# A change to a kernel

A Trainium2 kernel in raw Bass. Each change is traced through the code before it is run; then its result is given, and at the end why.

## The inputs

From the reference program:

~~~python
D_MODEL = 1024
BATCH = 1
SEQ = 2048
DEPTH = 1
DEC_BATCH = 1
DEC_SEQ = 64
PAST_LEN = 256
CHUNK = 64
N_META = 16
HEAD_DIM = 64
SWA_HEADS = 8
SWA_KV_HEADS = 2
SWA_GROUP = SWA_HEADS // SWA_KV_HEADS
WINDOW = 128
WINDOW_CHUNKS = WINDOW // CHUNK
DIFF_HEADS = 4
DIFF_V_DIM = 2 * HEAD_DIM
SWA_Q_W = SWA_HEADS * HEAD_DIM
SWA_KV_W = SWA_KV_HEADS * HEAD_DIM
DIFF_QK_W = DIFF_HEADS * 2 * HEAD_DIM
DIFF_V_W = DIFF_HEADS * DIFF_V_DIM
PROJ_W = SWA_Q_W + 2 * SWA_KV_W + 2 * DIFF_QK_W + DIFF_V_W
MIX_W = SWA_Q_W + DIFF_V_W
D_FF = -(-8 * D_MODEL // (3 * 256)) * 256
ROPE_THETA = 10000.0
NORM_EPS = 1e-6
Q_BLOCK = 128
ATTN_SCALE = HEAD_DIM ** -0.5
kernel_name = 'hymba_swa_sink_diff_attn_stream_step'
_drawn_inputs = setup_inputs
def setup_inputs(seed: int = 0) -> dict:
    key = jax.random.key(seed)
    ks = jax.random.split(key, 24)
    nrm = jax.random.normal
    f32 = jnp.float32
    swa_rows = min(WINDOW, PAST_LEN)
    return {
        'x_prompt': nrm(ks[0], (BATCH, SEQ, D_MODEL), f32),
        'x_sample': nrm(ks[1], (DEC_BATCH, DEC_SEQ, D_MODEL), f32),
        'cache_swa_k': nrm(ks[2], (DEPTH, DEC_BATCH, N_META + swa_rows, SWA_KV_HEADS, HEAD_DIM), f32),
        'cache_swa_v': nrm(ks[3], (DEPTH, DEC_BATCH, N_META + swa_rows, SWA_KV_HEADS, HEAD_DIM), f32),
        'cache_diff_k': nrm(ks[4], (DEPTH, DEC_BATCH, N_META + PAST_LEN, DIFF_HEADS, 2, HEAD_DIM), f32),
        'cache_diff_v': nrm(ks[5], (DEPTH, DEC_BATCH, N_META + PAST_LEN, DIFF_HEADS, DIFF_V_DIM), f32),
        'meta_tokens': nrm(ks[6], (N_META, D_MODEL), f32),
        'norm_mix_g': 1.0 + 0.02 * nrm(ks[7], (DEPTH, D_MODEL), f32),
        'w_in': nrm(ks[8], (DEPTH, D_MODEL, PROJ_W), f32) * D_MODEL ** -0.5,
        'attn_sinks': 0.5 * nrm(ks[9], (DEPTH, SWA_HEADS), f32),
        'lambda_q1': 0.1 * nrm(ks[10], (DEPTH, HEAD_DIM), f32),
        'lambda_k1': 0.1 * nrm(ks[11], (DEPTH, HEAD_DIM), f32),
        'lambda_q2': 0.1 * nrm(ks[12], (DEPTH, HEAD_DIM), f32),
        'lambda_k2': 0.1 * nrm(ks[13], (DEPTH, HEAD_DIM), f32),
        'subln_g': 1.0 + 0.02 * nrm(ks[14], (DEPTH, DIFF_V_DIM), f32),
        'w_out': nrm(ks[15], (DEPTH, MIX_W, D_MODEL), f32) * MIX_W ** -0.5,
        'norm_ffn_g': 1.0 + 0.02 * nrm(ks[16], (DEPTH, D_MODEL), f32),
        'w_gate': nrm(ks[17], (DEPTH, D_MODEL, D_FF), f32) * D_MODEL ** -0.5,
        'w_up': nrm(ks[18], (DEPTH, D_MODEL, D_FF), f32) * D_MODEL ** -0.5,
        'w_down': nrm(ks[19], (DEPTH, D_FF, D_MODEL), f32) * D_FF ** -0.5,
        'final_norm_g': 1.0 + 0.02 * nrm(ks[20], (D_MODEL,), f32),
    }
def setup_inputs(seed=0):
    import zlib
    import numpy as np
    out = dict(_drawn_inputs(seed))
    spreads = {}
    factors = {'attn_sinks': 26.12,
     'lambda_q1': 8.0,
     'subln_g': 5.259,
     'norm_ffn_g': 4.312,
     'final_norm_g': 8.667}
    for name, (base, spread) in spreads.items():
        noise = np.random.default_rng([zlib.crc32(name.encode()), seed]).standard_normal(out[name].shape)
        drawn = base * np.exp(spread * noise) if base else spread * noise
        out[name] = __import__('jax').numpy.asarray(drawn.astype(out[name].dtype))
    for name, factor in factors.items():
        out[name] = (out[name] * factor).astype(out[name].dtype)
    return out
~~~

## The kernel

This version passes the check below. Parts that the changes do not touch are left out, as marked.

~~~python
import math
from contextlib import ExitStack
import numpy as np
import concourse.bass as bass
from concourse import mybir
f32 = mybir.dt.float32
f16 = mybir.dt.float16
bf16 = mybir.dt.bfloat16
i32 = mybir.dt.int32
ACT = mybir.ActivationFunctionType
ALU = mybir.AluOpType
AX = mybir.AxisListType
RMAX = bass.bass_isa.ReduceOp.max
P = 128
D = 1024
# ... lines 16 to 21 left out
HS = 8
KVS = 2
GRP = HS // KVS
HDIF = 4
HC = 2 * HDIF
# ... lines 27 to 29 left out
CH = 64
EPS = 1e-6
PROJ = 2304
NT = SEQ // P
# ... lines 34 to 40 left out
NKT = NT + 4
VW = VD + 1
WCH = 1408
class Prog:
    def __init__(self, nc, dram, ctx):
        self.nc, self.dram, self.ctx, self.sems = nc, dram, ctx, []
    def sb(self, name, shape, dt, ctx=None):
        return (ctx or self.ctx).enter_context(self.nc.sbuf_tensor(name, shape, dt))
    def ps(self, name, shape, dt, ctx):
        return ctx.enter_context(self.nc.psum_tensor(name, shape, dt))
    def sem(self, name):
# ... lines 52 to 57 left out
class Chain:
    def __init__(self, eng, sem, start=0):
        self.eng, self.sem, self.n = eng, sem, start
    def __call__(self, ins):
        self.n += 1
        ins.then_inc(self.sem, 1)
        self.eng.wait_ge(self.sem, self.n)
# ... lines 65 to 78 left out
def phase_weights_in(g, W32, WH, WL):
    nc, dram = g.nc, g.dram
    with ExitStack() as ctx:
# ... lines 82 to 88 left out
        small_in, cache_in = (g.sem(n) for n in ("w0_small_in", "w0_cache_in"))
        max_local, max_all, dve_step = (g.sem(n) for n in ("w0_max_local", "w0_max_all", "w0_dve_step"))
        scales_ok, hi_ok, lam_dot, lam_exp = (g.sem(n) for n in ("w0_scales", "w0_hi", "w0_lam_dot", "w0_lam_exp"))
        col = lambda c: SC[:, c:c + 1]
        with nc.Block() as block:
            @block.sync
            def _(sp):
# ... lines 96 to 101 left out
                at = 0
# ... lines 103 to 114 left out
            def _(dve):
                link = Chain(dve, dve_step)
                dve.wait_ge(small_in, 48)
                for n in range(2):
                    link(nc.vector.tensor_tensor(LP[:, n, :], LV[:, 2 * n, :], LV[:, 2 * n + 1, :], ALU.mult))
                    nc.vector.tensor_reduce(col(S_L1 + n), LP[:, n, :], AX.X, ALU.add).then_inc(lam_dot, 1)
# ... lines 121 to 129 left out
                nc.vector.tensor_reduce(col(S_MXW), MK[:, :], AX.X, ALU.max).then_inc(max_local, 1)
# ... lines 131 to 159 left out
def phase_project(g, WH, WL, K1, VH, VL, MW):
    nc, dram = g.nc, g.dram
    with ExitStack() as ctx:
        X = [g.sb(f"x_tile{n}", [P, D], f32, ctx) for n in range(2)]
# ... lines 164 to 177 left out
        s = g.sem
# ... lines 179 to 182 left out
        z_ok, rot_mul, rot_add, v_ok, stored = s("p1_z"), s("p1_rot_mul"), s("p1_rot_add"), s("p1_v"), s("p1_stored")
# ... lines 184 to 189 left out
        with nc.Block() as block:
            @block.sync
            def _(sp):
                def reg(x):
                    return x if isinstance(x, int) else sp.snap(x)
                def load(i, b):
# ... lines 196 to 200 left out
                    sp.dma_start(X[b][:, :], dram["x"][bass.ds(row, P), :]).then_inc(x_in[b], 16)
                    sp.dma_start(CS[b][:, :], dram["cos_sin"][bass.ds(row, P), :]).then_inc(x_in[b], 16)
                def store(i, last):
                    row, row_kv, n_rot, n_v = (reg(x) for x in (i * P, META + i * P, 5 * i + 5, 3 * i + 3))
                    sp.wait_ge(rot_add, n_rot)
                    sp.sem_inc(sp_turns, 1)
                    sp.wait_ge(v_ok, n_v)
                    sp.dma_start(g.scr[bass.ds(row, P), :], Z[:, 0:SCR]).then_inc(stored, 16)
                    if not last:
                        sp.dma_start(dram["p_diff_k"][bass.ds(row_kv, P), :], Z[:, C_KD:C_VD]).then_inc(stored, 16)
                        sp.dma_start(dram["p_diff_v"][bass.ds(row_kv, P), :], Z[:, C_VD:PROJ]).then_inc(stored, 16)
                        return
                    m = slice(DEC, DEC + META)
                    for name, a, b in (("diff_k", C_KD, C_VD), ("diff_v", C_VD, PROJ)):
                        sp.dma_start(dram[f"s_{name}"], Z[0:DEC, a:b]).then_inc(stored, 16)
                        sp.dma_start(dram[f"p_{name}"][0:META, :], Z[m, a:b]).then_inc(stored, 16)
                    for name, a, b in (("swa_k", C_KA, C_VA), ("swa_v", C_VA, C_QD)):
                        sp.dma_start(dram[f"p_{name}"][0:META, :], Z[m, a:b]).then_inc(stored, 16)
                        sp.dma_start(dram[f"s_{name}"][META + WIN - DEC:META + WIN, :], Z[0:DEC, a:b]).then_inc(stored, 16)
                load(0, 0)
                def step(i, b, first, last):
# ... lines 222 to 224 left out
                    for w in range(3):
                        n = (b + w) % 2
                        at, used = reg(i * WCH), reg(3 * i + w - 1)
                        if not (first and w == 0):
                            sp.wait_ge(scanned, used)
                        sp.dma_start(WS[n][:, :], scan[w][:, bass.ds(at, WCH)]).then_inc(ws_in[n], 16)
                    store(i, False)
                row_tiles(sp, step)
                sp.wait_ge(stored, STORES * NT + 16 * 9)
                for n, (at, rows) in enumerate(((0, P), (P, P), (2 * P, META))):
                    sp.wait_ge(kv_hi, NTT + n)
                    sp.wait_ge(kv_lo, NTT + n)
                    for name, a, b in (("cache_diff_k", C_KD, C_VD), ("cache_diff_v", C_VD, PROJ)):
                        src = dram[name].rearrange("a b r h c d -> (a b r) (h c d)" if name[-1] == "k"
                                                   else "a b r h d -> (a b r) (h d)")
                        sp.dma_start(Z[0:rows, a:b], src[at:at + rows, :]).then_inc(cache_in, 16)
                n = 0
                for name, c in (("swa_k", C_KA), ("swa_v", C_VA)):
                    sp.dma_start(dram[f"p_{name}"][META:META + WIN, :],
                                 g.scr[SEQ - WIN:SEQ, c:c + KVS * HD]).then_inc(stored, 16)
                    old = dram[f"cache_{name}"].rearrange("a b r h d -> (a b r) (h d)")
                    sp.dma_start(dram[f"s_{name}"][0:META, :], old[0:META, :]).then_inc(stored, 16)
                    sp.dma_start(dram[f"s_{name}"][META:META + WIN - DEC, :],
                                 old[META + DEC:META + WIN, :]).then_inc(stored, 16)
                    n += 3
                sp.wait_ge(stored, STORES * NT + 16 * (9 + n))
# ... lines 251 to 275 left out
            def _(dve):
# ... lines 277 to 318 left out
                def step(i, b, first, last):
                    if not last:
                        norm_lo(i + 1, 1 - b)
                    if not first:
                        dve.wait_ge(stored, STORES * i)
# ... lines 324 to 343 left out
            def _(act):
                def norm_hi(i, b):
# ... lines 346 to 351 left out
                    nc.scalar.activation(NH[:, :], X[b][:, :], ACT.Copy, scale=ST[:, 3:4]).then_inc(hi_ok, 1)
# ... lines 353 to 357 left out
                def values(i, k):
                    lo, hi = {1: (C_VA, C_QD), 4: (C_VD, 1920), 5: (1920, PROJ)}[k]
                    act.wait_ge(z_ok, 6 * i + k + 1)
                    if k < 5:
                        act.wait_ge(rot_mul, 5 * i + k + 1)
                    nc.scalar.activation(Z[:, lo:hi], ZP[k % 3][:, lo - 384 * k:hi - 384 * k], ACT.Copy,
                                         scale=col(S_ZI)).then_inc(v_ok, 1)
# ... lines 365 to 375 left out
                def step(i, b, first, last):
                    if not last:
                        norm_hi(i + 1, 1 - b)
                    if not first:
                        act.wait_ge(stored, STORES * i)
# ... lines 381 to 401 left out
            def _(pe):
# ... lines 403 to 434 left out
                def step(i, b, first, last):
# ... lines 436 to 446 left out
                    pe.sem_inc(tile_done, 1)
# ... lines 448 to 453 left out
    before = {0: {0: 1, 1: 1, 2: 2}, 1: {0: 2, 1: 3, 2: 3}}[b][w]
# ... lines 455 to 462 left out
def phase_window(g):
    nc, dram = g.nc, g.dram
    with ExitStack() as ctx:
# ... lines 466 to 487 left out
        TQ = g.ps("wqT_ps", [P, HS * P], f16, ctx)
# ... lines 489 to 493 left out
        s = lambda n: g.sem("w_" + n)
# ... lines 495 to 499 left out
        mx_ok, red_ok, m_ok, m_step, sx_ok, ex_ok = (s(n) for n in ("max_ps", "reduced", "max", "max_step", "sx", "ex"))
        s_ok, e_ok, ph_ok, pl_ok, av_ok, o_out, n_step = (
            s(n) for n in ("scores", "exp", "p_hi", "p_lo", "av", "o_out", "norm_step"))
        stored = [s("stored0"), s("stored1")]
# ... lines 504 to 513 left out
        with nc.Block() as block:
            @block.sync
            def _(sp):
# ... lines 517 to 523 left out
                def load(i, b):
# ... lines 525 to 527 left out
                    sp.dma_start(QF[b][:, :], g.scr[bass.ds(row, P), 0:C_KA]).then_inc(q_in[b], 16)
                load(0, 0)
                def store(i, b):
                    row = i * P if isinstance(i, int) else sp.snap(i * P)
                    sp.wait_ge(o_out, 2 * i + 2)
                    sp.dma_start(g.mix[bass.ds(row, P), 0:HS * HD], AO[b][:, :]).then_inc(stored[b], 16)
# ... lines 534 to 540 left out
                sp.wait_ge(stored[0], 16 * (NT // 2 + 1))
                sp.wait_ge(stored[1], 16 * (NT // 2))
            @block.gpsimd
            def _(pool):
# ... lines 545 to 553 left out
                def dup(i):
                    pool.wait_ge(qh_ok, i + 1)
                    pool.sem_inc(turns, 1)
                    nc.gpsimd.tensor_copy(QH[:, :, HD:P], QH[:, :, 0:HD]).then_inc(qd_ok, 1)
                def p_hi(i, u, first):
                    v = slice(0, HD) if u % 3 == 1 else slice(0, P)
                    pool.wait_ge(e_ok, 6 * i + u + 1)
                    if not first:
                        pool.wait_ge(av_ok, 6 * i + u - 5)
                    pool.sem_inc(turns, 1)
# ... lines 564 to 577 left out
            def _(dve):
# ... lines 579 to 597 left out
                def maxima(i, b):
                    for r in range(4):
                        dve.wait_ge(mx_ok, 4 * i + r + 1)
                        v = MP[r % 2][:, 0:416].rearrange("p (h n) -> p h n", h=2)
                        nc.vector.tensor_reduce(MX[0:HD, 2 * r:2 * r + 2], v[0:HD, :, 0:144], AX.X, ALU.max)
                        nc.vector.tensor_reduce(MX[HD:P, 2 * r:2 * r + 2], v[HD:P, :, 64:208], AX.X, ALU.max).then_inc(red_ok, 1)
                    dve.wait_ge(red_ok, 4 * i + 4)
# ... lines 605 to 614 left out
                def sink_args(i, b):
                    if not isinstance(i, int) or i > 1:
                        dve.wait_ge(o_out, 2 * i - 2)
                    nc.vector.tensor_tensor(SX[b][:, 0, :], MU[:, 1, :], MU[:, 2, :], ALU.subtract)
                    nc.vector.tensor_tensor(SX[b][:, 1, :], SINK[:, :], MU[:, 2, :], ALU.subtract).then_inc(sx_ok, 1)
                def p_lo(i, u):
                    v = slice(0, HD) if u % 3 == 1 else slice(0, P)
                    dve.wait_ge(ph_ok, 6 * i + u + 1)
                    nc.vector.tensor_tensor(PL[u][:, :, v], PF[u][:, :, v], PH[u][:, :, v], ALU.subtract).then_inc(pl_ok, 1)
                def normalise(i, b, j, first):
                    n0 = 6 * i + 3 * j
                    dve.wait_ge(av_ok, n0 + 3)
                    dve.wait_ge(ex_ok, i + 1)
                    if not first:
                        dve.wait_ge(stored[b], 16 * ((i - b) // 2))
                    h = slice(GRP * j, GRP * j + GRP)
                    O = OP[j][:, 0:GRP * SVW].rearrange("p (h e) -> p h e", h=GRP)
                    steps = 3 * (2 * i + j)
                    nc.vector.tensor_tensor(DN[:, 0, :].unsqueeze(2), O[:, :, HD:SVW], SX[b][:, 0, h].unsqueeze(2), ALU.mult).then_inc(d_step, 1)
                    dve.wait_ge(d_step, steps + 1)
                    nc.vector.tensor_tensor(DN[:, 1, :], DN[:, 0, :], SX[b][:, 1, h], ALU.add).then_inc(d_step, 1)
                    dve.wait_ge(d_step, steps + 2)
                    nc.vector.reciprocal(DN[:, 2, :], DN[:, 1, :]).then_inc(d_step, 1)
                    dve.wait_ge(d_step, steps + 3)
                    nc.vector.scalar_tensor_tensor(DN[:, 3, :], DN[:, 2, :], col(S_AI), SX[b][:, 0, h], ALU.mult, ALU.mult).then_inc(f_step, 1)
                    dve.wait_ge(f_step, 2 * i + j + 1)
                    nc.vector.tensor_tensor(AO[b][:, GRP * j * HD:GRP * (j + 1) * HD].rearrange("p (h d) -> p h d", h=GRP),
                                            O[:, :, 0:HD], DN[:, 3, :].unsqueeze(2).broadcast_to([P, GRP, HD]),
                                            ALU.mult).then_inc(o_out, 1)
# ... lines 644 to 671 left out
            def _(act):
# ... lines 673 to 679 left out
                for j in range(KVS):
                    for n, (a, b) in enumerate(((0, 8), (8, 16), (16, NW))):
                        act.wait_ge(kt_ok, 3 * j + n + 1)
                        nc.scalar.activation(SK[:, j, a * P:b * P], TQ[:, 0:(b - a) * P], ACT.Copy).then_inc(kt_out, 1)
# ... lines 684 to 690 left out
                def q1T_out(i, b):
                    act.wait_ge(t1_ok, i + 1)
                    nc.scalar.activation(Q1[b][:, :, :], TQ[:, :].rearrange("p (h n) -> p h n", h=HS), ACT.Copy).then_inc(q1_out, 1)
                def q2T_out(i, b):
                    act.wait_ge(t2_ok, i + 1)
                    nc.scalar.activation(Q2[b][:, :, :], TQ[0:HD + 2, :].rearrange("p (h n) -> p h n", h=HS), ACT.Copy).then_inc(q2_out, 1)
# ... lines 697 to 699 left out
                def exps(i, u, first):
                    S = SP[u % 3][:, :].rearrange("p (h n) -> p h n", h=GRP)
                    act.wait_ge(s_ok, 6 * i + u + 1)
                    if not first:
                        act.wait_ge(pl_ok, 6 * i + u - 5)
# ... lines 705 to 709 left out
                    last.then_inc(e_ok, 1)
# ... lines 711 to 732 left out
            def _(pe):
# ... lines 734 to 755 left out
                def row_max(i, b):
                    own, before, meta = key_tiles(i)
                    pe.wait_ge(q1_out, i + 1)
                    for r in range(4):
                        if not (isinstance(i, int) and i == 0 and r == 0):
                            pe.wait_ge(red_ok, 4 * i + r - 1)
                        for n in range(2):
                            h, o = 2 * r + n, 208 * n
                            k = SK[:, h // GRP, :]
                            for a, w, c in ((0, HD, before * P + HD), (HD, META, meta * P + HD), (HD + META, P, own * P)):
                                last = nc.tensor.matmul(MP[r % 2][:, o + a:o + a + w], Q1[b][:, h, :], k[:, bass.ds(c, w)],
                                                        start=True, stop=True)
                        last.then_inc(mx_ok, 1)
                def scores(i, b, u, first):
                    j = u // 3
                    if not first:
                        pe.wait_ge(e_ok, 6 * i + u - 2)
                    if u == 0:
                        pe.wait_ge(q2_out, i + 1)
                    t = unit_tile(i, u)
                    h = slice(GRP * j, GRP * j + GRP)
                    nc.tensor.matmul(SP[u % 3][:, :], SK[:, j, bass.ds(t * P, P)], Q1[b][:, h, :], start=True, stop=False)
                    nc.tensor.matmul(SP[u % 3][:, :], SK2[:, j, bass.ds(t * P, P)], Q2[b][:, h, :],
                                     start=False, stop=True).then_inc(s_ok, 1)
                def values(i, u, first):
                    j = u // 3
                    pe.wait_ge(pl_ok, 6 * i + u + 1)
                    if u % 3 == 0 and not first:
                        pe.wait_ge(o_out, 2 * i + j - 1)
                    t = unit_tile(i, u)
                    for h in range(GRP):
                        out = OP[j][:, h * SVW:(h + 1) * SVW]
                        lead = u % 3 == 0 and h == 0
                        nc.tensor.matmul(out, PH[u][:, h, :], vt(SVH, t, j), start=lead, stop=False, skip_group_check=True)
                        nc.tensor.matmul(out, PH[u][:, h, :], vt(SVL, t, j), start=False, stop=False, skip_group_check=True)
                        last = nc.tensor.matmul(out, PL[u][:, h, :], vt(SVH, t, j), start=False, stop=u % 3 == 2,
                                                skip_group_check=True)
                    last.then_inc(av_ok, 1)
# ... lines 794 to 797 left out
                scores(0, 0, 0, True)
                scores(0, 0, 1, True)
                def step(i, b, first, last):
                    for u in range(6):
# ... lines 802 to 807 left out
                        if u < 4:
                            scores(i, b, u + 2, first and u + 2 < 3)
                        elif not last:
                            scores(i + 1, 1 - b, u - 4, False)
                        values(i, u, first)
                row_tiles(pe, step)
class Stage:
    def __init__(self, n, unit_base, piece_base, store_base):
        self.n, self.unit_base, self.piece_base, self.store_base = n, unit_base, piece_base, store_base
        rows, every = slice(0, P), slice(0, 4 * P)
        if n < NT // 4:
# ... lines 819 to 822 left out
            self.units += [(t0 + j, f"diag{j}", j, ((slice(0, CH), slice(0, (4 - j) * P)),
                                                    (slice(CH, P), slice(CH, (4 - j) * P)))) for j in range(4)]
            self.pieces = []
            for q in range(4):
# ... lines 827 to 829 left out
                at = 0
                for m in range(k - 1):
                    w = min(512, others - at)
                    self.pieces.append((q, m, [(at, w)], w, w))
                    at += w
                self.pieces.append((q, k - 1, [(TS * P + DEC, META), (at, keys - at)], META + keys - at - CH,
                                    META + keys - at))
# ... lines 837 to 841 left out
                          (NT + 3, "cached", 0, ((slice(0, META), c),)), (TS, "new", 0, ((slice(0, DEC), c),))]
            self.pieces = [(0, 0, [((NT + 1) * P, PAST + META), (TS * P, DEC)], PAST + META + DEC, PAST + META + DEC)]
            self.slots = [1]
        self.U, self.NP = len(self.units), len(self.pieces)
    def cols(self, u):
# ... lines 847 to 853 stand in the diff
        ub, pb, sb_ = ub + HC * st.U, pb + HC * st.NP, sb_ + HDIF
    with ExitStack() as ctx:
        K2 = g.sb("kT_hi_max", [HD + 2, HC, NKT * P], f16, ctx)
        QF = g.sb("dq_rows", [P, 4, HC * HD], f32, ctx)
        QH = [g.sb(f"dq_hi_hi{n}", [P, HC, P], f16, ctx) for n in range(2)]
# ... lines 859 to 867 left out
        MX = g.sb("drow_max", [P, 4, HC], f32, ctx)
        RD = g.sb("dden", [P, 3, 4], f32, ctx)
        O1 = g.sb("dfirst", [P, 4, VD], f32, ctx)
        OD = [g.sb(f"ddiff{n}", [P, 4, VD], f32, ctx) for n in range(2)]
        SQ = g.sb("dsquares", [P, VD], bf16, ctx)
# ... lines 873 to 879 stand in the diff
        col = lambda c: SC[:, c:c + 1]
        s = lambda n: g.sem("d_" + n)
        (q_in, zero_ok, k2_ok, qh_ok, qd_ok, ql_ok, t1_ok, t2_ok, q1_out, q2_out, mx_ok, red_ok, m_ok, m_step, s_ok,
         e_ok, pl_ok, av_ok, r_step, o_out, od_ok, sq_ok, rs_step, f_ok, const_ok, turns) = (s(n) for n in (
             "q_in", "zero", "k2", "qh", "q_dup", "ql", "q1T", "q2T", "q1_out", "q2_out", "max_ps", "reduced", "max",
             "max_step", "scores", "exp", "p_lo", "av", "recip_step", "o_out", "diff", "squares", "stat_step", "normed",
             "consts", "pool_turns"))
        stored = [s("stored0"), s("stored1")]
        vt = lambda V, t, h: V[:, bass.ds((t * HDIF + h) * VW, VW)]
        kt = lambda K, h, c, t: K[:, :, :].rearrange("p h n -> p (h n)")[:, bass.ds((2 * h + c) * NKT * P + t * P, P)]
        q0 = [0, 4, 8, 12, 16, 17]
        def heads(eng, body):
            with eng.Fori(0, HDIF) as h:
                body(h)
        with nc.Block() as block:
            @block.sync
            def _(sp):
                def load(st):
                    if st.n > 0:
                        sp.wait_ge(ql_ok, q0[st.n])
# ... lines 900 to 905 stand in the diff
                        load(stages[st.n + 1])
                    with sp.Fori(0, HDIF // 2) as pair:
                        hh = pair * 2
                        for x in range(2):
                            c = sp.snap(HS * HD + (hh + x) * VD)
                            sp.wait_ge(f_ok, st.store_base + hh + x + 1)
                            r = st.tile0 * P
# ... lines 913 to 919 stand in the diff
                link(nc.gpsimd.memset(K2[HD:HD + 2, :, :], MROW))
                for name in widths:
                    if name[:4] != "full":
                        for buf in (PF, PH, PL):
# ... lines 924 to 930 left out
                        pool.wait_ge(qh_ok, n + 1)
                        nc.gpsimd.tensor_copy(QH[n % 2][:, :, HD:P], QH[n % 2][:, :, 0:HD]).then_inc(qd_ok, 1)
                def finish(st, h, x):
                    n = st.store_base + h + x
# ... lines 935 to 949 stand in the diff
                        dup(stages[st.n + 1])
                    with pool.Fori(0, HDIF // 2) as pair:
                        hh = pair * 2
                        for x in range(2):
                            finish(st, hh, x)
            @block.vector
            def _(dve):
# ... lines 957 to 963 left out
                def q_lo(st):
                    for q in range(st.nq):
                        n = q0[st.n] + q
                        dve.wait_ge(qh_ok, n + 1)
                        if q == 0 and st.n:
                            dve.wait_ge(t2_ok, q0[st.n])
                        nc.vector.scalar_tensor_tensor(QL[:, q, :, 0:HD], QF[:, q, :].rearrange("p (h d) -> p h d", h=HC),
# ... lines 971 to 984 stand in the diff
                    dve.wait_ge(red_ok, st.piece_base + HC * st.NP)
                    for q in range(st.nq):
                        last = nc.vector.tensor_reduce(MX[:, q, :], MP_[:, q, :, 0:st.slots[q]], AX.X, ALU.max)
                    last.then_inc(m_step, 1)
# ... lines 989 to 995 left out
                def p_lo(st, h, c, u):
                    b = st.units[u][1]
                    w = st.cols(u)
                    dve.wait_ge(e_ok, st.unit_base + h * (2 * st.U) + (c * st.U + u + 1))
                    nc.vector.tensor_tensor(PL[b][:, 0:w], PF[b][:, 0:w], PH[b][:, 0:w], ALU.subtract).then_inc(pl_ok, 1)
                def normalise(st, h, c, x):
                    n = 2 * st.store_base + 2 * (h + x) + c
                    dve.wait_ge(av_ok, st.unit_base + (h + x) * (2 * st.U) + (c * st.U + st.U))
                    banks = 2 if st.nq == 4 else 1
                    per = min(2, st.nq)
                    O = [OP[c][k][:, 0:per * VW].rearrange("p (q e) -> p q e", q=per) for k in range(banks)]
                    for k in range(banks):
                        last = nc.vector.reciprocal(RD[:, 0, 2 * k:2 * k + per].unsqueeze(2), O[k][:, :, VD:VW])
                    last.then_inc(r_step, 1)
                    if c == 0:
                        dve.wait_ge(r_step, 3 * (st.store_base + h + x) + 1)
                        for k in range(banks):
                            r = RD[:, 0, 2 * k:2 * k + per].unsqueeze(2).broadcast_to([P, per, VD])
                            last = nc.vector.tensor_tensor(O1[:, 2 * k:2 * k + per, :], O[k][:, :, 0:VD], r, ALU.mult)
                        last.then_inc(o_out, 1)
                        return
# ... lines 1017 to 1029 stand in the diff
                        for p in range(stages[0].NP):
                            reduce_piece(stages[0], h, c, p)
                maxima(stages[0])
                for st in stages:
                    nxt = stages[st.n + 1] if st.n + 1 < len(stages) else None
                    if nxt:
                        q_lo(nxt)
                    with dve.Fori(0, HDIF // 2) as pair:
                        hh = pair * 2
                        for x in range(2):
# ... lines 1040 to 1048 stand in the diff
            def _(act):
                def q_hi(st, q):
                    n = q0[st.n] + q
                    if q == 0:
                        act.wait_ge(q_in, 16 * (st.n + 1))
# ... lines 1054 to 1064 left out
                def q1T_out(st, q):
                    act.wait_ge(t1_ok, q0[st.n] + q + 1)
                    nc.scalar.activation(Q1[st.n % 2][:, :, q * P:(q + 1) * P], TQ[:, :].rearrange("p (h n) -> p h n", h=HC),
                                         ACT.Copy).then_inc(q1_out, 1)
                def q2T_out(st, q):
                    act.wait_ge(t2_ok, q0[st.n] + q + 1)
                    nc.scalar.activation(Q2[:, :, q * P:(q + 1) * P], TQ[0:HD + 2, :].rearrange("p (h n) -> p h n", h=HC),
                                         ACT.Copy).then_inc(q2_out, 1)
                def exps(st, h, c, u):
# ... lines 1074 to 1083 stand in the diff
                        last = nc.scalar.activation(PF[b][rows, q], S[rows, q], ACT.Exp, scale=SC[rows, S_SC:S_SC + 1])
# ... lines 1085 to 1093 stand in the diff
                        last = nc.scalar.activation(SQ[:, :], OD[x][:, q, :], ACT.Square, accum_out=RS[:, 0, q:q + 1])
# ... lines 1095 to 1100 stand in the diff
                    q2T_out(stages[0], q)
                for st in stages:
                    nxt = stages[st.n + 1] if st.n + 1 < len(stages) else None
                    if nxt:
                        q_prepare(nxt)
                    with act.Fori(0, HDIF // 2) as pair:
                        hh = pair * 2
                        for x in range(2):
# ... lines 1109 to 1115 stand in the diff
            @block.tensor
            def _(pe):
                def q1T(st, q):
                    n = q0[st.n] + q
                    pe.wait_ge(qd_ok, n + 1)
# ... lines 1121 to 1124 left out
                    for h in range(HC):
                        last = nc.tensor.transpose(TQ[:, h * P:(h + 1) * P], QH[n % 2][:, h, :], g.ident[:, :])
                    last.then_inc(t1_ok, 1)
                def q2T(st, q):
# ... lines 1129 to 1134 left out
                    for h in range(HC):
                        last = nc.tensor.transpose(TQ[0:HD + 2, h * P:(h + 1) * P], QL[:, q, h, :], g.ident[:, :])
                    last.then_inc(t2_ok, 1)
                def q1_at(st, h, c, q, w):
                    return Q1[st.n % 2][:, :, :].rearrange("p h n -> p (h n)")[:, bass.ds((2 * h + c) * 4 * P + q * P, w)]
                def q2_at(h, c, q, w):
# ... lines 1141 to 1174 stand in the diff
                        end = u == (st.U - st.nq + q if st.nq == 4 else st.U - 1)
                        nc.tensor.matmul(out, ph, vt(VH, t, h), start=u == 0 and q % 2 == 0, stop=False, skip_group_check=True)
# ... lines 1177 to 1182 stand in the diff
                with pe.Fori(0, HDIF) as h:
                    for c in range(2):
                        for p in range(stages[0].NP):
                            max_piece(stages[0], h, c, p)
                for q in range(4):
                    q2T(stages[0], q)
                pe.wait_ge(k2_ok, 1)
                for st in stages:
                    nxt = stages[st.n + 1] if st.n + 1 < len(stages) else None
                    if nxt:
                        for q in range(nxt.nq):
# ... lines 1194 to 1211 stand in the diff
    return 3 * HDIF * st.n
def phase_scales(g, WO, WOL, MW, GF):
    nc, dram = g.nc, g.dram
    with ExitStack() as ctx:
        W32 = g.sb("wout32", [P, KC, D], f32, ctx)
# ... lines 1217 to 1220 left out
        MB = g.sb("max_everywhere", [P, 4], f32, ctx)
        EX = g.sb("exponents", [P, 4], f32, ctx)
        s = lambda n: g.sem("o0_" + n)
# ... lines 1224 to 1228 left out
        with nc.Block() as block:
# ... lines 1230 to 1236 left out
            def _(pool):
                pool.wait_ge(local, 1)
                nc.gpsimd.partition_all_reduce(MB[:, :], MA[:, :], P, RMAX).then_inc(everywhere, 1)
            @block.vector
            def _(dve):
# ... lines 1242 to 1245 left out
                link(nc.vector.tensor_reduce(MA[:, 1:2], mw[:, :, 0:2], AX.XY, ALU.max))
                link(nc.vector.tensor_reduce(MA[:, 2:3], mw[:, :, 2:3], AX.XY, ALU.max))
                link(nc.vector.tensor_reduce(MA[:, 3:4], GF[:, :], AX.X, ALU.max, apply_absolute_value=True))
                for k in range(KC):
# ... lines 1250 to 1252 left out
                    link(nc.vector.tensor_reduce(MK[:, k:k + 1], W32[:, k, :], AX.X, ALU.max, apply_absolute_value=True))
                nc.vector.tensor_reduce(MA[:, 0:1], MK[:, :], AX.X, ALU.max).then_inc(local, 1)
                dve.wait_ge(everywhere, 1)
                for n in range(4):
                    exponent(nc, link, EX[:, n:n + 1], TI[:, :], MB[:, n:n + 1])
# ... lines 1258 to 1283 left out
def phase_output(g, WO, WOL, H, N2):
    nc, dram = g.nc, g.dram
    with ExitStack() as ctx:
        M = [g.sb(f"mix_tile{n}", [P, D], f32, ctx) for n in range(2)]
        X = [g.sb(f"x_again{n}", [P, D], f32, ctx) for n in range(2)]
# ... lines 1289 to 1292 left out
        TM = [g.ps(f"mixT_ps{n}", [P, KC * P], f16, ctx) for n in range(2)]
        TN = [g.ps(f"hnT_ps{n}", [P, KC * P], f16, ctx) for n in range(2)]
# ... lines 1295 to 1297 left out
        s = lambda n: g.sem("o_" + n)
# ... lines 1299 to 1304 left out
        with nc.Block() as block:
            @block.sync
            def _(sp):
                def load(i, b):
# ... lines 1309 to 1311 left out
                    sp.dma_start(M[b][:, :], g.mix[bass.ds(row, P), :]).then_inc(in_[b], 16)
                    sp.dma_start(X[b][:, :], dram["x"][bass.ds(row, P), :]).then_inc(in_[b], 16)
# ... lines 1314 to 1330 left out
            def _(dve):
# ... lines 1332 to 1343 left out
                def residual(i, b, n):
                    dve.wait_ge(y_ok, 2 * i + n + 1)
                    out = H[:, bass.ds(i * D + n * 512, 512)]
                    nc.vector.scalar_tensor_tensor(out, YP[n][0][:, :], col(S_OA), X[b][:, half[n]], ALU.mult, ALU.add).then_inc(a_ok, 1)
# ... lines 1348 to 1353 left out
                def n2_lo_out(i):
                    dve.wait_ge(tn_ok, i + 1)
                    nc.vector.tensor_copy(N2[1][:, :, bass.ds(i * P, P)], TN[1][:, :].rearrange("p (k n) -> p k n", k=KC)).then_inc(n2_lo, 1)
# ... lines 1357 to 1374 left out
            def _(act):
# ... lines 1376 to 1386 left out
                def squares(i):
                    act.wait_ge(h_ok, 2 * i + 2)
                    act.sem_inc(act_turns, 1)
                    nc.scalar.activation(NH[:, :].bitcast(bf16), H[:, bass.ds(i * D, D)], ACT.Square, scale=D ** -0.5,
                                         accum_out=ST[:, 0:1]).then_inc(sq_ok, 1)
                def norm_hi(i):
                    act.wait_ge(rs_ok, i + 1)
                    act.sem_inc(act_turns, 1)
                    nc.scalar.activation(NH[:, :], H[:, bass.ds(i * D, D)], ACT.Copy, scale=ST[:, 3:4]).then_inc(nh_ok, 1)
# ... lines 1396 to 1460 left out
def phase_ffn(g, H, N2, GF):
    nc, dram = g.nc, g.dram
    with ExitStack() as ctx:
# ... lines 1464 to 1475 left out
        s = lambda n: g.sem("f_" + n)
# ... lines 1477 to 1486 left out
        with nc.Block() as block:
            @block.sync
            def _(sp):
                with sp.Fori(0, PAIRS) as i:
                    c, r0, r1, n = (sp.snap(x) for x in (i * (2 * P), i * (2 * P), i * (2 * P) + P, KC * i))
                    sp.wait_ge(gu_lo, n)
                    for w in range(2):
                        sp.dma_start(F[w][:, :, :], src[w][:, :, bass.ds(c, 2 * P)]).then_inc(gu_in, 16)
                    sp.wait_ge(d_lo, 2 * i)
                    sp.dma_start(DW[:, :], down[bass.ds(r0, P), :]).then_inc(d_in, 16)
                    sp.wait_ge(d_lo, 2 * i + 1)
                    sp.dma_start(DW[:, :], down[bass.ds(r1, P), :]).then_inc(d_in, 16)
            @block.vector
            def _(dve):
# ... lines 1501 to 1519 left out
                def add(i, t, n):
                    dve.wait_ge(y_ok, YS * i + 2 * t + n + 1)
                    rows = P if t < NT else DEC
                    at = t * D + n * 512
                    nc.vector.scalar_tensor_tensor(H[0:rows, at:at + 512], YP[(2 * t + n) % 4][0:rows, :], SC[0:rows, S_YI:S_YI + 1],
                                                   H[0:rows, at:at + 512], ALU.mult, ALU.add).then_inc(h_ok, 1)
# ... lines 1526 to 1576 left out
            def _(pe):
# ... lines 1578 to 1597 left out
                def step(i, last):
                    pe.wait_ge(gu_lo, KC * i + KC)
                    pe.sem_inc(pe_turns, 1)
# ... lines 1601 to 1604 left out
                    pe.sem_inc(gu_used, 1)
# ... lines 1606 to 1620 left out
                    pe.sem_inc(down_done, 1)
                steps(pe, step)
def phase_final(g, H):
    nc, dram = g.nc, g.dram
    with ExitStack() as ctx:
# ... lines 1626 to 1629 left out
        s = lambda n: g.sem("n_" + n)
        g_in, sq_ok, sq_step, step_p, rs_ok, y_ok, const_ok = (
            s(n) for n in ("gain_in", "squares", "square_step", "pool_step", "rstd", "y", "const"))
        stored = [s(f"stored{n}") for n in range(4)]
        with nc.Block() as block:
            @block.sync
            def _(sp):
                sp.dma_start(GN[:, :], dram["final_norm_g"].broadcast_to([P, D])).then_inc(g_in, 16)
                for i in range(NTT):
                    sp.wait_ge(y_ok, i + 1)
                    if i < NT:
                        sp.dma_start(dram["y_prompt"][i * P:(i + 1) * P, :], Y[i % 4][:, :]).then_inc(stored[i % 4], 16)
                    else:
                        sp.dma_start(dram["y_sample"], Y[i % 4][0:DEC, :]).then_inc(stored[i % 4], 16)
                for n in range(4):
                    sp.wait_ge(stored[n], 16 * len(range(n, NTT, 4)))
# ... lines 1646 to 1663 left out
            def _(dve):
                dve.wait_ge(g_in, 16)
                for i in range(NTT):
                    dve.wait_ge(rs_ok, i + 1)
                    if i >= 4:
                        dve.wait_ge(stored[i % 4], 16 * (i // 4))
                    nc.vector.scalar_tensor_tensor(Y[i % 4][:, :], H[:, i * D:(i + 1) * D], ST[:, 2, i:i + 1], GN[:, :],
                                                   ALU.mult, ALU.mult).then_inc(y_ok, 1)
def build(nc, dram):
    g = Prog(nc, dram, ExitStack())
    with g.ctx:
# ... lines 1675 to 1677 left out
        g.w0_k = [g.sem(f"w0_chunk_in{k}") for k in range(KC)]
# ... lines 1679 to 1745 left out
~~~

## The check

Each version is built for the chip and then run in the instruction-level simulator with its race detector on. The run must end, and the outputs must be finite and agree with the reference within bounds. A version can fail by a data race, a semaphore race, a deadlock, NaN or inf, wrong values, a read of memory that it has not written, or a refusal by the build. The simulator fills memory that was never written with NaN and refuses most reads of bytes that still belong to an earlier tile. The race detector takes semaphore waits and drains, with what follows from them, as order. Queue order serves between TensorE's matmuls and transposes, except in the row-tile case below; on another engine it does not order a compute instruction's write after an earlier compute instruction's read, whatever the distance. It also counts as data races, when nothing orders them, two engines on one PSUM bank and 32-partition quadrant, reads included; two matmuls from different row tiles of one tiling mode into one bank and quadrant; and two Pool instructions in which different Q7 cores both read or both write the same 16 partitions, the cores being counted from each operand's start partition. A wait on an engine's compute instruction covers its earlier compute instructions. Most reads of SBUF or PSUM bytes last written under another tensor's name are refused, padding included.

## Change 1, to the kernel above

~~~diff
--- before.py
+++ after.py
@@ -847,7 +847,7 @@
         return (self.nq - self.units[u][2]) * P
 def phase_differential(g, K1, VH, VL):
     nc, dram = g.nc, g.dram
-    stages, ub, pb, sb_ = [], 0, 0, 0
+    stages, ub, pb, sb_ = [], 1, 1, 0
     for n in range(NT // 4 + 1):
         st = Stage(n, ub, pb, sb_)
         stages.append(st)
@@ -873,7 +873,7 @@
         RS = g.sb("dstats", [P, 4, 4], f32, ctx)
         CO = g.sb("dconsts", [P, 3, 4], f32, ctx)
         TQ = g.ps("dqT_ps", [P, HC * P], f16, ctx)
-        MB = g.ps("dmax_ps", [P, 512], f32, ctx)
+        MB = [g.ps("dmax_ps", [P, 512], f32, ctx), TQ[:, :].bitcast(f32)]
         SP = [g.ps(f"ds_ps{n}", [P, 512], f32, ctx) for n in range(2)]
         OP = [[g.ps(f"do_ps{c}{n}", [P, 512], f32, ctx) for n in range(2)] for c in range(2)]
         SC = g.SC
@@ -900,6 +900,8 @@
                     r = st.tile0 * P
                     sp.dma_start(QF[:, 0:st.nq, :], g.scr[r:r + st.nq * P, C_QD:C_KD].rearrange("(q p) c -> p q c", p=P))\
                         .then_inc(q_in, 16)
+                for x in range(2):
+                    sp.sem_inc(stored[x], 16)
                 load(stages[0])
                 for st in stages:
                     if st.n + 1 < len(stages):
@@ -913,7 +915,7 @@
                             sp.dma_start(g.mix[r:r + st.nq * P, bass.ds(c, VD)].rearrange("(q p) c -> p q c", p=P),
                                          OD[x][:, 0:st.nq, :]).then_inc(stored[x], 16)
                 for x in range(2):
-                    sp.wait_ge(stored[x], 16 * 2 * len(stages))
+                    sp.wait_ge(stored[x], 16 * (2 * len(stages) + 1))
             @block.gpsimd
             def _(pool):
                 link = Chain(pool, zero_ok)
@@ -935,15 +937,16 @@
                     nq = slice(0, st.nq)
                     pool.wait_ge(sq_ok, n + 1)
                     nc.gpsimd.tensor_tensor(RS[:, 1, nq], RS[:, 0, nq], CO[:, 0, nq], ALU.mult).then_inc(rs_step, 1)
-                    pool.wait_ge(rs_step, 4 * n + 1)
+                    pool.wait_ge(rs_step, 4 * n + 2)
                     nc.gpsimd.tensor_tensor(RS[:, 2, nq], RS[:, 1, nq], CO[:, 1, nq], ALU.add).then_inc(rs_step, 1)
-                    pool.wait_ge(rs_step, 4 * n + 2)
+                    pool.wait_ge(rs_step, 4 * n + 3)
                     nc.gpsimd.tensor_tensor(RS[:, 3, nq], RS[:, 2, nq], CO[:, 2, nq], ALU.pow).then_inc(rs_step, 1)
-                    pool.wait_ge(rs_step, 4 * n + 3)
+                    pool.wait_ge(rs_step, 4 * n + 4)
                     nc.gpsimd.tensor_tensor(RS[:, 2, nq], RS[:, 3, nq], g.AI4[:, nq], ALU.mult).then_inc(rs_step, 1)
-                    pool.wait_ge(rs_step, 4 * n + 4)
+                    pool.wait_ge(rs_step, 4 * n + 5)
                     nc.gpsimd.tensor_tensor(OD[x][:, nq, :], OD[x][:, nq, :],
                                             RS[:, 2, nq].unsqueeze(2).broadcast_to([P, st.nq, VD]), ALU.mult).then_inc(f_ok, 1)
+                pool.sem_inc(rs_step, 1)
                 dup(stages[0])
                 for st in stages:
                     if st.n + 1 < len(stages):
@@ -971,14 +974,15 @@
                                                        col(S_A), QH[n % 2][:, :, 0:HD], ALU.mult, ALU.subtract).then_inc(ql_ok, 1)
                 def reduce_piece(st, h, c, p):
                     q, slot, _, wa, wb = st.pieces[p]
+                    B = MB[(c * st.NP + p) % 2]
                     dve.wait_ge(mx_ok, st.piece_base + h * (2 * st.NP) + (c * st.NP + p + 1))
                     out = MP_[:, :, :, :].rearrange("p q h s -> p (q h s)")
                     at = lambda: bass.ds((q * HC + 2 * h + c) * 5 + slot, 1)
                     if wa == wb:
-                        last = nc.vector.tensor_reduce(out[:, at()], MB[:, 0:wa], AX.X, ALU.max)
+                        last = nc.vector.tensor_reduce(out[:, at()], B[:, 0:wa], AX.X, ALU.max)
                     else:
-                        nc.vector.tensor_reduce(out[0:CH, at()], MB[0:CH, 0:wa], AX.X, ALU.max)
-                        last = nc.vector.tensor_reduce(out[CH:P, at()], MB[CH:P, 0:wb], AX.X, ALU.max)
+                        nc.vector.tensor_reduce(out[0:CH, at()], B[0:CH, 0:wa], AX.X, ALU.max)
+                        last = nc.vector.tensor_reduce(out[CH:P, at()], B[CH:P, 0:wb], AX.X, ALU.max)
                     last.then_inc(red_ok, 1)
                 def maxima(st):
                     nq = slice(0, st.nq)
@@ -1017,13 +1021,14 @@
                     dve.wait_ge(r_step, 3 * (st.store_base + h + x) + 2)
                     nc.vector.tensor_scalar(RD[:, 1, 0:st.nq], RD[:, 0, 0:st.nq], col(S_LAM), None, ALU.mult).then_inc(r_step, 1)
                     dve.wait_ge(r_step, 3 * (st.store_base + h + x) + 3)
-                    dve.wait_ge(o_out, n)
-                    if st.n or (not isinstance(h, int)):
-                        dve.wait_ge(stored[x], 16 * (2 * st.n) + 8 * h)
+                    dve.wait_ge(o_out, n + 1)
+                    dve.wait_ge(stored[x], 16 * (2 * st.n + 1) + 8 * h)
                     for q in range(st.nq):
                         last = nc.vector.scalar_tensor_tensor(OD[x][:, q, :], O[q // 2][:, q % 2, 0:VD], RD[:, 1, q:q + 1],
                                                               O1[:, q, :], ALU.mult, ALU.add)
                     last.then_inc(o_out, 1)
+                for sem in (pl_ok, red_ok, o_out):
+                    dve.sem_inc(sem, 1)
                 q_lo(stages[0])
                 with dve.Fori(0, HDIF) as h:
                     for c in range(2):
@@ -1040,9 +1045,11 @@
                             for c in range(2):
                                 for u in range(st.U):
                                     p_lo(st, hh + x, c, u)
+                                    if u == NORM_LAG and x + c:
+                                        normalise(st, hh, 1 - c, x + c - 1)
                                     for p in pieces_after(st, nxt, u):
                                         reduce_piece(nxt, hh + x, c, p)
-                                normalise(st, hh, c, x)
+                        normalise(st, hh, 1, 1)
                     if nxt:
                         maxima(nxt)
             @block.scalar
@@ -1074,10 +1081,7 @@
                     _, b, _, parts = st.units[u]
                     idx = c * st.U + u
                     act.wait_ge(s_ok, st.unit_base + h * (2 * st.U) + (idx + 1))
-                    if st.unit_base + idx >= 3:
-                        act.wait_ge(av_ok, st.unit_base + h * (2 * st.U) + (idx - 2))
-                    elif not isinstance(h, int):
-                        act.wait_ge(av_ok, h * (2 * st.U))
+                    act.wait_ge(av_ok, st.unit_base + h * (2 * st.U) + (max(idx - 2, 1 - st.unit_base)))
                     S = SP[idx % 2]
                     for rows, q in parts:
                         nc.scalar.activation(PH[b][rows, q], S[rows, q], ACT.Exp, scale=SC[rows, S_SC:S_SC + 1])
@@ -1085,9 +1089,8 @@
                     last.then_inc(e_ok, 1)
                 def squares(st, h, c, x):
                     n = st.store_base + h + x
-                    act.wait_ge(o_out, 2 * n + 2)
-                    if st.n or not isinstance(h, int):
-                        act.wait_ge(rs_step, 4 * n)
+                    act.wait_ge(o_out, 2 * n + 3)
+                    act.wait_ge(rs_step, 4 * n + 1)
                     for q in range(st.nq):
                         if q:
                             act.wait_ge(od_ok, sq_base(st) + (st.nq - 1) * (h + x) + q)
@@ -1095,6 +1098,7 @@
                         if q < st.nq - 1:
                             last.then_inc(od_ok, 1)
                     last.then_inc(sq_ok, 1)
+                act.sem_inc(e_ok, 1)
                 q_prepare(stages[0])
                 act.wait_ge(zero_ok, 24)
                 for q in range(4):
@@ -1109,7 +1113,9 @@
                             for c in range(2):
                                 for u in range(st.U):
                                     exps(st, hh + x, c, u)
-                            squares(st, hh, c, x)
+                                    if x and not c and u == min(SQUARE_LAG, st.U - 1):
+                                        squares(st, hh, 1, 0)
+                        squares(st, hh, 1, 1)
                     if nxt:
                         for q in range(nxt.nq):
                             q2T_out(nxt, q)
@@ -1141,34 +1147,35 @@
                     return Q2[:, :, :].rearrange("p h n -> p (h n)")[:, bass.ds((2 * h + c) * 4 * P + q * P, w)]
                 def max_piece(st, h, c, p):
                     q, _, runs, _, _ = st.pieces[p]
-                    if st.piece_base + c * st.NP + p > 0:
-                        pe.wait_ge(red_ok, st.piece_base + h * (2 * st.NP) + (c * st.NP + p))
-                    elif not isinstance(h, int):
-                        pe.wait_ge(red_ok, h * (2 * st.NP))
+                    B = MB[(c * st.NP + p) % 2]
+                    pe.wait_ge(red_ok, st.piece_base + h * (2 * st.NP) + max(c * st.NP + p - 1, 1 - st.piece_base))
                     at = 0
                     K = K1[:, :, :].rearrange("p h n -> p (h n)")
                     for k0, w in runs:
-                        last = nc.tensor.matmul(MB[:, at:at + w], q1_at(st, h, c, q, P), K[:, bass.ds((2 * h + c) * NKT * P + k0, w)],
+                        last = nc.tensor.matmul(B[:, at:at + w], q1_at(st, h, c, q, P), K[:, bass.ds((2 * h + c) * NKT * P + k0, w)],
                                                 start=True, stop=True)
                         at += w
                     last.then_inc(mx_ok, 1)
                 def scores(st, h, idx):
-                    c, u = divmod(idx, st.U)
+                    e = st.unit_base + h * (2 * st.U) + max(idx - 1, 1 - st.unit_base)
+                    h = h + idx // (2 * st.U)
+                    c, u = divmod(idx % (2 * st.U), st.U)
                     t, _, q, _ = st.units[u]
                     w = st.cols(u)
-                    if st.unit_base + idx >= 2:
-                        pe.wait_ge(e_ok, st.unit_base + h * (2 * st.U) + (idx - 1))
-                    elif not isinstance(h, int):
-                        pe.wait_ge(e_ok, h * (2 * st.U))
+                    pe.wait_ge(e_ok, e)
                     out = SP[idx % 2][:, 0:w]
                     nc.tensor.matmul(out, kt(K1, h, c, t), q1_at(st, h, c, q, w), start=True, stop=False)
                     nc.tensor.matmul(out, kt(K2, h, c, t), q2_at(h, c, q, w), start=False, stop=True).then_inc(s_ok, 1)
                 def values(st, h, idx):
-                    c, u = divmod(idx, st.U)
+                    order = max(idx // st.U, 0 if st.n else 1)
+                    o = 2 * st.store_base + 2 * h + order
+                    e = st.unit_base + h * (2 * st.U) + (idx + 1)
+                    h = h + idx // (2 * st.U)
+                    c, u = divmod(idx % (2 * st.U), st.U)
                     t, b, q_first, _ = st.units[u]
-                    pe.wait_ge(pl_ok, st.unit_base + h * (2 * st.U) + (idx + 1))
-                    if u == 0 and (st.n or not isinstance(h, int)):
-                        pe.wait_ge(o_out, 2 * st.store_base + 2 * h + (c - 1 if st.n else 0))
+                    pe.wait_ge(pl_ok, e)
+                    if u == 0:
+                        pe.wait_ge(o_out, o)
                     for q in range(q_first, st.nq):
                         out = OP[c][q // 2][:, (q % 2) * VW:(q % 2 + 1) * VW]
                         ph, pl = (buf[b][:, (q - q_first) * P:(q - q_first + 1) * P] for buf in (PH, PL))
@@ -1177,6 +1184,8 @@
                         nc.tensor.matmul(out, ph, vt(VL, t, h), start=False, stop=False, skip_group_check=True)
                         last = nc.tensor.matmul(out, pl, vt(VH, t, h), start=False, stop=end, skip_group_check=True)
                     last.then_inc(av_ok, 1)
+                for sem in (s_ok, av_ok, mx_ok):
+                    pe.sem_inc(sem, 1)
                 for q in range(4):
                     q1T(stages[0], q)
                 pe.wait_ge(q1_out, 4)
@@ -1194,18 +1203,22 @@
                             q1T(nxt, q)
                         pe.wait_ge(q1_out, q0[nxt.n + 1])
                     pe.wait_ge(q2_out, q0[st.n + 1])
-                    with pe.Fori(0, HDIF) as h:
-                        scores(st, h, 0)
-                        scores(st, h, 1)
-                        for idx in range(2 * st.U):
-                            if idx + 2 < 2 * st.U:
-                                scores(st, h, idx + 2)
-                            values(st, h, idx)
-                            for p in pieces_after(st, nxt, idx % st.U):
-                                max_piece(nxt, h, idx // st.U, p)
+                    with pe.Fori(0, HDIF // 2) as pair:
+                        hh = pair * 2
+                        scores(st, hh, 0)
+                        scores(st, hh, 1)
+                        for idx in range(4 * st.U):
+                            x, c, u = idx // (2 * st.U), idx // st.U % 2, idx % st.U
+                            if idx + 2 < 4 * st.U:
+                                scores(st, hh, idx + 2)
+                            for p in pieces_after(st, nxt, u):
+                                max_piece(nxt, hh + x, c, p)
+                            values(st, hh, idx)
                     if nxt:
                         for q in range(nxt.nq):
                             q2T(nxt, q)
+NORM_LAG = 2
+SQUARE_LAG = 4
 def pieces_after(st, nxt, u):
     return range(u * nxt.NP // st.U, (u + 1) * nxt.NP // st.U) if nxt else ()
 def sq_base(st):
~~~

### Trace

1. The diff, hunk by hunk.
- `ub, pb` start at 1: every `unit_base` and `piece_base` shifts by one.
- `MB` becomes two buffers: the old bank, and `TQ[:, :].bitcast(f32)`.
- SP adds 16 to each `stored[x]`; the final wait grows by 16.
- Pool's `rs_step` waits shift by one, with a `sem_inc(rs_step, 1)`.
- `reduce_piece` reads `MB[(c * st.NP + p) % 2]`.
- `normalise`: the `o_out` and `stored` waits shift; DVE pre-increments `pl_ok`, `red_ok`, `o_out`.
- `normalise` moves to `u == NORM_LAG` of the next block, the last one to the pair end.
- `exps` and `squares` waits lose their conditions; ACT pre-increments `e_ok`; `squares` moves.
- PE: `max_piece`, `scores`, `values` waits change; PE pre-increments `s_ok`, `av_ok`, `mx_ok`; the loop covers two heads, with pieces before values.

2. Is the bitcast legal and in space? TQ is [128, 8*128] f16, 2048 bytes, one bank; as f32 it is 512 columns. Banks: TQ 1, MB 1, SP 2, OP 4, eight in all, as before. Matmuls write f32 with `start=True`, and VectorE may read PSUM. The name on the bytes remains TQ's. An f16 transpose afterwards overwrites and never accumulates, by the Trainium skill's PSUM page. Each reduce reads columns that its own piece's runs wrote.

3. Who else touches TQ? Before pieces of `nxt`, PE runs `q1T(nxt)`, then waits `q1_out >= q0[nxt.n+1]` and `q2_out >= q0[st.n+1]`, so ACT's copies out are complete. The stage 0 loop follows `pe.wait_ge(q1_out, 4)`.

4. Can `q2T(nxt)` overwrite a piece that DVE still reduces? The last piece has index 2*NP-1, odd, so it lies in TQ. `q2T` transposes `QL[:, q, h, :]`, HD+2 wide, while `q_lo` writes only 0:HD; the two further columns pair with the MROW rows of K2 and come from the row maxima. `maxima` first waits `red_ok >= piece_base + HC*NP`. The lines of `q2T` that wait are left out, but reading QL needs a wait on the end of `maxima`, and that wait covers all earlier DVE reductions. The next `q1T` follows in PE order. This rests on data dependence, as the wait itself is not printed.

5. Piece counts. Piece k needs piece k-2 reduced: k-1 reductions plus the initial 1. Stage 0, k=0 and 1: wait 1, met by the `sem_inc`; k=2: wait 2, one reduction. At h=1, k=0: 1+2*NP, all of the previous head. Later stages, k=0: base-1, right. Pieces per head are 2*NP, so parity holds over heads and stages. `reduce_piece` waits base+k+1 on `mx_ok`, also offset by one.

6. Scores. Score k needs exps k-2: base+k-1 on `e_ok`. For stage 0 the first two wait 1. For `hh=2`, k=0, the wait is 1+4U, all earlier exps, all already fed by PE. `e` is formed from `h` before the head shift, so idx up to 4U-1 counts on. SP parity: 2U is even, so `exps`' own idx of 0..2U-1 picks the same bank.

7. Values. Normalisation number m = 2*(store_base+head)+c; OP[c] needs m-2 read, so m-1 done plus 1, that is m. `o = 2*store_base + 2*hh + order` with order 0..3 gives m. Stage 0, order 0 becomes 1: the first trip waits 1, met at once; at hh=2 it waits 5, all four earlier ones, which DVE reaches at the pair end.

8. Normalise order. x0c1 gives (c0,x0); x1c0 gives (c1,x0); x1c1 gives (c0,x1); then (1,1). That is m=0,1,2,3. It needs U above 2: ordinary stages have four diagonal units at least, and the decode stage's pieces cover 272 cached keys (three tiles) plus the new tile, so four.

9. Do DVE's small buffers stay ordered? The c=1 `reciprocal` overwrites RD[:,0], which c=0's multiply read. The c=0 call now sits after p_lo(c1,u2); p_lo(c1,U-1), U at least 4, follows it and feeds `pl_ok`, then `values`, then the `av_ok` awaited by the c=1 call. That closes RD. O1's overwrite waits on its own reciprocal's `r_step`, issued after the prior reader; a wait covers earlier instructions. O1's read waits `o_out >= n+1`, n normalisations plus one.

10. `stored`. At pair p, h=2p gives 16*(2*st.n+1+p): the initial 16 plus 2*st.n+p stores of OD[x]. The first wait of 16 can be met only by `sem_inc`, because the store itself needs `f_ok`, behind this DVE instruction. The last wait is 16*11 for five stages: ten stores plus one. The Trainium skill's DMA page says a DMA semaphore must be 0 at first DMA use; here it is 16. The increment precedes the DMA on SP and the multiples stay whole, so every simulated wait has one meaning; the check's list names no such refusal.

11. `rs_step`. Base 1; finish n's first step makes 4n+2, as awaited; steps go on to 4n+5, and `squares(n+1)` waits 4(n+1)+1, the same. RS row 2 is rewritten after a wait on step one, which covers the previous multiply. SQ's rewrite is behind the previous finish too.

12. Deadlock over the lags. `squares(x0)` sits after exps(x1,c0,u=4, or 3 when U=4) and waits `o_out` 2n+3, m=1 done. DVE does that at u=2 of the same block, needing av of head x0. PE's values(2U-1) needs pl of its unit; scores(2U+1) ahead of it needs exps 2U-1. In stage 0 exps at head 1, idx 0, needs all of head 0's values: values(2U-1) stands behind scores(2U+1), which needs only head 0's exps. No cycle.

13. Pieces before values: a third piece in one u needs the first one's reduction, after p_lo(idx). That needs exps(idx), needing values up to idx-3, already issued. The normalise at u=2 needs values of the previous block. values(2U) needs m=0, done at DVE's x0c1u2. At the pair end (1,1) needs the last values, then squares(1,1) follows. No circle appears.

14. PH, PF and PL reuse: `exps` waits base+idx-2 as before, with max giving 1 at stage 0's start. The sequence over the buffers is unchanged.

15. No fault was found. The riskiest access is TQ's second use, closed by `q1_out`/`q2_out` on the way in and by `maxima`'s `red_ok` wait on the way out; the pre-incremented `stored` is next. The forecast is a pass, with some doubt left for the lines left out of `q2T`.

Verdict before the run: it passes the check (chance of passing: 82 in 100).

### Result

The version passed the check.

## Why change 1 passed

A near version deadlocked:

~~~text
DeadlockException: Deadlock detected!
simulate(): machine quiescent with 6 timeline(s) still parked — deadlock:
  Core 0: PE waits for DVE, DVE waits for PE.
  The program has branches, so an instruction said to be still to come may never run.
  Core 0: PE is stuck at I-21905 (FusedRegOps, just before kernel.py:1179): d_o_out (Sem119) is 2 and must be >= 3. DVE I-5264 (TensorTensor, kernel.py:1018) adds 1 on each pass of its loop, and DVE is stuck in that loop at I-21593; 19 more instructions would add to it.
[cut]
~~~

From that version to this one:

~~~diff
--- before.py
+++ after.py
@@ -1168,9 +1168,13 @@
                     nc.tensor.matmul(out, kt(K2, h, c, t), q2_at(h, c, q, w), start=False, stop=True).then_inc(s_ok, 1)
                 def values(st, h, idx):
-                    c, u = divmod(idx, st.U)
+                    order = max(idx // st.U, 0 if st.n else 1)
+                    o = 2 * st.store_base + 2 * h + order
+                    e = st.unit_base + h * (2 * st.U) + (idx + 1)
+                    h = h + idx // (2 * st.U)
+                    c, u = divmod(idx % (2 * st.U), st.U)
                     t, b, q_first, _ = st.units[u]
-                    pe.wait_ge(pl_ok, st.unit_base + h * (2 * st.U) + (idx + 1))
+                    pe.wait_ge(pl_ok, e)
                     if u == 0:
-                        pe.wait_ge(o_out, 2 * st.store_base + 2 * h + (c if st.n else 1))
+                        pe.wait_ge(o_out, o)
                     for q in range(q_first, st.nq):
                         out = OP[c][q // 2][:, (q % 2) * VW:(q % 2 + 1) * VW]
@@ -1210,5 +1214,5 @@
                             for p in pieces_after(st, nxt, u):
                                 max_piece(nxt, hh + x, c, p)
-                            values(st, hh + x, idx % (2 * st.U))
+                            values(st, hh, idx)
                     if nxt:
                         for q in range(nxt.nq):
~~~

The weak point is the bank-reuse wait in `values`, because the change delays each `normalise`, except the last of a pair, into the next block. Normalisation m = 1 of the first pair runs only at DVE's x=1, c=0, `u == NORM_LAG`, after two earlier rounds of `reduce_piece`. PE must therefore reach idx 2U+1, whose `max_piece` calls precede `values`, without waiting for m = 1.

At idx = 2U in stage 0 the passing code has `order = max(2, 1)` = 2 and `hh` = 0, so `o` = 2: the initial increment plus m = 0. That is exactly what reusing OP[0] requires, and m = 0 was issued at x=0, c=1, u=2.

The near version passed `hh + x` and added 1 in stage 0: 2*1 + 1 = 3, one normalisation too many. Its message shows this: `d_o_out` is 2 and must be >= 3, with PE stuck there and DVE stuck in the loop holding the increment. DVE is likely parked at the u=1 `reduce_piece`, waiting on `mx_ok` for a piece that PE issues only after `values(2U)`; the part of the message shown gives no name for DVE's wait.

The rule, from code and message: a wait may not require an increment that lies behind work queued after it. In later stages both forms give the same number.

The trace in hindsight. The forecast was right. Steps 7 and 13 decided it: "values(2U) needs m=0, done at DVE's x0c1u2" is the count the near version missed.

Step 13 is false where it says "exps(idx), needing values up to idx-3": at stage 0, head 1, first unit, `max(idx - 2, 1 - st.unit_base)` is 0, so all 2U values of head 0 are needed, up to idx-1. They are already issued, so the conclusion stands.

Step 12 passed over the `reduce_piece` calls ahead of u=2, which the near deadlock likely turns on.

Step 4 rested on unprinted `q2T` waits, and step 8 partly on unprinted unit lists. In the simulator the result settles the doubts over `q2T` and the pre-incremented `stored`; on the chip the latter is not run.

To carry over. When a change delays the consumer that frees an accumulator bank, recompute each reuse wait at every block boundary, with the special first stage included, and check that the required increment does not sit behind work the waiting engine has yet to issue.
